# A change to a kernel

A Trainium2 kernel in raw Bass. Each change is traced through the code before it is run; then its result is given, and at the end why.

## The inputs

From the reference program:

~~~python
D_MODEL = 1024
BATCH = 1
SEQ = 512
DEPTH = 1
ATTN_HEADS = 8
ATTN_HEAD_DIM = 64
ATTN_WIDTH = ATTN_HEADS * ATTN_HEAD_DIM
HGRN_HEADS = 8
HGRN_HEAD_DIM = 64
HGRN_WIDTH = HGRN_HEADS * HGRN_HEAD_DIM
MIX_WIDTH = ATTN_WIDTH + HGRN_WIDTH
IN_SIZES = (ATTN_WIDTH, ATTN_WIDTH, ATTN_WIDTH, HGRN_WIDTH, HGRN_WIDTH, HGRN_WIDTH, HGRN_WIDTH)
IN_WIDTH = sum(IN_SIZES)
MOBA_BLOCK = 256
MOBA_TOPK = 3
Q_BLOCK = 64
HGRN_CHUNK = 64
N_BUCKETS = 32
MAX_DISTANCE = 128
N_GROUPS = 4
EXPERTS_PER_GROUP = 4
N_EXPERTS = N_GROUPS * EXPERTS_PER_GROUP
EXPERT_TOPK = 2
D_EXPERT = 512
LN_EPS = 1e-5
RMS_EPS = 1e-6
DEEPNORM_ALPHA = (2.0 * DEPTH) ** 0.25
DEEPNORM_BETA = (8.0 * DEPTH) ** -0.25
kernel_name = 'hybrid_moba_hgrn2_hiermoe_deepnorm'
_drawn_inputs = setup_inputs
def setup_inputs(seed: int = 0) -> dict:
    key = jax.random.key(seed)
    ks = jax.random.split(key, 20)
    f32 = jnp.float32
    nrm = lambda k, shape: jax.random.normal(k, shape, f32)
    beta = DEEPNORM_BETA
    col_scale = jnp.concatenate([jnp.full((s,), sc, f32) for s, sc in
                                 zip(IN_SIZES, (1.0, 1.0, beta, 1.0, 1.0, beta, 1.0))])
    return {
        'x': nrm(ks[0], (BATCH, SEQ, D_MODEL)),
        'w_in': nrm(ks[1], (DEPTH, D_MODEL, IN_WIDTH)) * D_MODEL ** -0.5 * col_scale,
        't5_bias': nrm(ks[2], (N_BUCKETS, ATTN_HEADS)) * 0.5,
        'hgrn_lb_logits': nrm(ks[3], (DEPTH + 1, HGRN_WIDTH)) * 0.5,
        'hgrn_norm_w': 1.0 + 0.01 * nrm(ks[4], (DEPTH, HGRN_WIDTH)),
        'w_o': nrm(ks[5], (DEPTH, MIX_WIDTH, D_MODEL)) * MIX_WIDTH ** -0.5 * beta,
        'ln1_g': 1.0 + 0.01 * nrm(ks[6], (DEPTH, D_MODEL)),
        'ln1_b': 0.01 * nrm(ks[7], (DEPTH, D_MODEL)),
        'w_group': nrm(ks[8], (DEPTH, D_MODEL, N_GROUPS)) * D_MODEL ** -0.5,
        'b_group': 0.01 * nrm(ks[9], (DEPTH, N_GROUPS)),
        'w_expert': nrm(ks[10], (DEPTH, N_GROUPS, D_MODEL, EXPERTS_PER_GROUP)) * D_MODEL ** -0.5,
        'b_expert': 0.01 * nrm(ks[11], (DEPTH, N_GROUPS, EXPERTS_PER_GROUP)),
        'w_gate': nrm(ks[12], (DEPTH, N_EXPERTS, D_MODEL, D_EXPERT)) * D_MODEL ** -0.5,
        'w_up': nrm(ks[13], (DEPTH, N_EXPERTS, D_MODEL, D_EXPERT)) * D_MODEL ** -0.5,
        'w_down': nrm(ks[14], (DEPTH, N_EXPERTS, D_EXPERT, D_MODEL)) * D_EXPERT ** -0.5 * beta,
        'ln2_g': 1.0 + 0.01 * nrm(ks[15], (DEPTH, D_MODEL)),
        'ln2_b': 0.01 * nrm(ks[16], (DEPTH, D_MODEL)),
    }
def setup_inputs(seed=0):
    import zlib
    import numpy as np
    out = dict(_drawn_inputs(seed))
    spreads = {}
    factors = {'t5_bias': 3.17,
     'hgrn_lb_logits': 2.69,
     'hgrn_norm_w': 8.0,
     'ln1_g': 4.435,
     'ln1_b': 4.144,
     'b_group': 8.0,
     'b_expert': 8.0,
     'ln2_g': 5.722,
     'ln2_b': 5.715}
    for name, (base, spread) in spreads.items():
        noise = np.random.default_rng([zlib.crc32(name.encode()), seed]).standard_normal(out[name].shape)
        drawn = base * np.exp(spread * noise) if base else spread * noise
        out[name] = jnp.asarray(drawn.astype(out[name].dtype))
    for name, factor in factors.items():
        out[name] = (out[name] * factor).astype(out[name].dtype)
    return out
~~~

## The kernel

This version passes the check below. Parts that the changes do not touch are left out, as marked.

~~~python
import math
from contextlib import ExitStack
import numpy as np
import concourse.bass as bass
from concourse import mybir
F32 = mybir.dt.float32
F32R = mybir.dt.float32r
BF16 = mybir.dt.bfloat16
I32 = mybir.dt.int32
U32 = mybir.dt.uint32
ALU = mybir.AluOpType
ACT = mybir.ActivationFunctionType
AX = mybir.AxisListType
P = 128
SEQ, D, WIDTH, HEADS, DH = 512, 1024, 512, 8, 64
T = SEQ // P
KD = D // P
PAIRS = HEADS // 2
CH = 64
NCH = SEQ // CH
# ... lines 21 to 25 left out
SCALE = DH ** -0.5
# ... lines 27 to 35 left out
RING = 12
# ... lines 37 to 57 left out
def shape_constants():
# ... lines 59 to 62 left out
    s, t = np.arange(P)[:, None] % CH, np.arange(CH)[None, :]
# ... lines 64 to 66 left out
    c[:, C_SCAN:C_SCAN + SEQ] = (np.arange(SEQ) % CH != 0)[None]
# ... lines 68 to 87 left out
def build(nc, t, out):
    with ExitStack() as ctx:
        def sb(name, shape, dt=F32):
            return ctx.enter_context(nc.sbuf_tensor(name, shape, dt))
        def sem(name):
            return ctx.enter_context(nc.semaphore(name))
# ... lines 94 to 98 left out
        strip_dram = nc.dram_tensor("strip_dram", (HEADS, STRIP), F32).ap()
# ... lines 100 to 119 left out
        def flat(slot):
            return ring[:, slot, :]
        x_tok = ring[:, 10:12, :].rearrange("p a (b d) -> p (a b) d", d=D)
        hq = flat(3).rearrange("p (a s) -> p a s", a=PAIRS)
        hk = flat(4).rearrange("p (a s) -> p a s", a=PAIRS)
        hb = flat(5).rearrange("p (a s) -> p a s", a=PAIRS)
        wlev = [flat(n).rearrange("p (a s) -> p a s", a=PAIRS) for n in LEVEL_SLOTS]
        qe = flat(8).rearrange("p (a s) -> p a s", a=PAIRS)
        logf = flat(9).rearrange("p (a s) -> p a s", a=PAIRS)
# ... lines 129 to 133 left out
        state = misc[:, 0:1024].rearrange("p (b a v) -> p b a v", b=2, a=PAIRS)
        gate = misc[:, 1024:3072].rearrange("p (i c) -> p i c", i=T)
        aq = flat(5).rearrange("p (a s) -> p a s", a=PAIRS)
        aq_hi, aq_lo = act_hi[:, 4:8, :], act_lo[:, 4:8, :]
        ak_hi = nc.alloc_sbuf_tensor_at("ak_hi", [P, PAIRS, SEQ], F32R, offset=ring_at + 6 * 4 * UNIT)
        ak_lo = nc.alloc_sbuf_tensor_at("ak_lo", [P, PAIRS, SEQ], F32R, offset=ring_at + 5 * 4 * UNIT)
# ... lines 140 to 142 left out
        qz = misc[:, 3072:5120].rearrange("p (a c h t) -> p a c h t", a=PAIRS, c=NCH, h=2)
        strip_sb = misc[0:HEADS, 3072:3072 + STRIP]
# ... lines 145 to 168 left out
        NU = HEADS * T
# ... lines 170 to 203 left out
        flast = small[:, 40:72].rearrange("p (a c) -> p a c", a=PAIRS)
# ... lines 205 to 235 left out
        psum = ctx.enter_context(nc.psum_tensor("psum", [P, 8, 512], F32))
# ... lines 237 to 246 left out
        s_w, s_qz, s_zero = sem("s_w"), sem("s_qz"), sem("s_zero")
        s_ket, s_ketok, s_kv, s_state = sem("s_ket"), sem("s_ketok"), sem("s_kv"), sem("s_state")
# ... lines 249 to 256 left out
        s_inter, s_rgated, s_mixr, s_flag = sem("s_inter"), sem("s_rgated"), sem("s_mixr"), sem("s_flag")
# ... lines 258 to 279 left out
        def bank(b, n=512):
            return psum[:, b, 0:n]
        def banks(b, n):
            return psum[:, b:b + n, :].rearrange("p b n -> p (b n)")
# ... lines 284 to 289 left out
        def _(sp):
# ... lines 291 to 333 left out
            for h in range(HEADS):
# ... lines 335 to 337 left out
            def expert_unit(m, e_g, e_d, slot):
                kind, half = m
                src, e = {"g": (wg, e_g), "u": (wu, e_g), "d": (wd, e_d)}[kind]
                sp.dma_start(ring[:, slot, :], src[bass.ds(e, 1), :, half * UNIT:(half + 1) * UNIT].rearrange("a p n -> (a p) n")).then_inc(s_raw[slot], 16)
# ... lines 342 to 352 left out
            def keep_sum(i, rows):
                sp.dma_start(acc_dram[rows * P:(rows + 1) * P, :], x1_out[:, i, :]).then_inc(s_acc, 16)
# ... lines 355 to 423 left out
            for half in range(2):
                sp.wait_ge(s_finlast, half + 1)
                cols = slice(half * D // 2, (half + 1) * D // 2)
# ... lines 427 to 430 left out
        def _(pool):
            pool.wait_ge(s_small, 16 * 3)
            pool.wait_ge(s_scan, PAIRS)
            b_ch = hb.rearrange("p a (c s) -> p (a c) s", s=CH)
            pool.tensor_tensor(wlev[1].rearrange("p a (c s) -> p (a c) s", s=CH), b_ch,
                               b_ch[:, :, CH - 1:CH].broadcast_to((P, PAIRS * NCH, CH)), ALU.subtract).then_inc(s_d, 1)
            for l, m in enumerate(LEVELS):
                if l == 1:
                    pool.wait_ge(s_ket, T)
                elif l >= 2:
                    pool.wait_ge(s_prod, 4 * (l - 2) + 8)
                src = hb.rearrange("p a (n s) -> p (a n) s", s=2 * m)
                pool.tensor_tensor(wlev[l].rearrange("p a (n s) -> p (a n) s", s=2 * m), src,
                                   src[:, :, m - 1:m].broadcast_to((P, SEQ * PAIRS // (2 * m), 2 * m)),
# ... lines 445 to 523 left out
        def _(pe):
            def three(dst, lh, ll, rh, rl, first, last, done=None):
                pe.matmul(dst, lh, rh, start=first, stop=False, skip_group_check=True)
                pe.matmul(dst, lh, rl, start=False, stop=False, skip_group_check=True)
                return pe.matmul(dst, ll, rh, start=False, stop=last, skip_group_check=True)
            def keep_warm(n, b, operand=ident):
                half = operand.bitcast(BF16)
                for _ in range(n):
                    pe.matmul(psum[:, b, 0:2 * P], half[:, 0:P], half, start=True, stop=True, skip_group_check=True)
# ... lines 533 to 535 left out
            def x_transpose(k):
                if k >= 4:
                    pe.wait_ge(s_xtlo, k - 3)
                for i in range(T):
                    last = pe.transpose(psum[:, 4 + k % 4, i * P:(i + 1) * P], x_tok[:, i, k * P:(k + 1) * P], ident)
# ... lines 541 to 545 left out
            def first_unit():
                for k in range(4):
# ... lines 548 to 551 left out
                    pe.wait_ge(s_xtlo, k + 1)
                    pe.wait_ge(s_lofirst, k + 1)
                    for j in range(4):
                        ws = slice(k * WIDTH + j * P, k * WIDTH + (j + 1) * P)
                        ins = three(bank(j), w_hi[:, 0, ws], w_lo[:, 0, ws], act_hi[:, k, :], act_lo[:, k, :], k == 0, False)
                ins.then_inc(s_used, 1)
            def project(n):
                by_channel = BLOCKS[n] in (0, 1, 3, 4)
                for h in range(2):
                    u = 2 * n + h
                    if u == 0:
                        first_unit()
                        continue
                    pe.wait_ge(s_lo, u + 1)
                    w = u % WBUF
                    if u == 1:
                        pe.wait_ge(s_xtlo, KD)
                    for j in range(4):
                        if h == 0 and n >= 1:
                            pe.wait_ge(s_evac, 4 * (n - 1) + j + 1)
                        for kk in range(4):
                            k = 4 * half_of(u) + kk
                            ws = slice(kk * WIDTH + j * P, kk * WIDTH + (j + 1) * P)
                            wr_ = slice(kk * WIDTH, (kk + 1) * WIDTH)
                            ts = slice(j * P, (j + 1) * P)
                            first, last = h == 0 and kk == 0, h == 1 and kk == 3
                            if by_channel:
                                ins = three(bank(j), w_hi[:, w, ws], w_lo[:, w, ws], act_hi[:, k, :], act_lo[:, k, :], first, last)
                            else:
                                ins = three(bank(j), act_hi[:, k, ts], act_lo[:, k, ts], w_hi[:, w, wr_], w_lo[:, w, wr_], first, last)
                            if kk == 3 and j == 3:
                                ins.then_inc(s_used, 1)
                            elif kk == 3 and h == 1:
                                ins.then_inc(s_bank, 1)
                            between(u, 4 * j + kk)
            def key_transpose(i):
                if i == 0:
                    pe.wait_ge(s_ke, 1)
                    pe.wait_ge(s_stripsb, 2)
                if i >= 2:
                    pe.wait_ge(s_ketok, i - 1)
                for a in range(PAIRS):
                    last = pe.transpose(psum[:, 6 + i % 2, a * P:(a + 1) * P], wlev[1][:, a, i * P:(i + 1) * P], ident)
                last.then_inc(s_ket, 1)
            def diagonal(q):
                pg, par = q // 2, q % 2
                rows = slice(64 * par, 64 * par + 64)
                if q == 0:
                    pe.wait_ge(s_evac, 8)
                    pe.wait_ge(s_kk, PAIRS)
                if q >= 2:
                    pe.wait_ge(s_copied, q - 1)
                for hh2 in range(2):
                    a = 2 * pg + hh2
                    for c in range(NCH):
                        cs = slice(c * CH, (c + 1) * CH)
                        o = psum[64 * (c % 2):64 * (c % 2) + 64, 4 + q % 2, hh2 * 256 + (c // 2) * CH:hh2 * 256 + (c // 2 + 1) * CH]
                        last = pe.matmul(o, hk[rows, a, cs], hq[rows, a, cs], start=(hh2 == 0 and c < 2), stop=True, skip_group_check=True)
                last.then_inc(s_prod, 1)
            def products(g):
                lev, a = g // 4 - 1, g % 4
                pe.wait_ge(s_copied, max(g - 3, 4))
                if g == 4:
                    pe.wait_ge(s_ketok, T)
                pe.wait_ge(s_w, lev + 1)
                pe.wait_ge(s_qz, 8 * lev + 2 * a + 2)
                for c in range(NCH):
                    o = psum[64 * (c % 2):64 * (c % 2) + 64, 4 + g % 4, (c // 2) * CH:(c // 2 + 1) * CH]
                    last = pe.matmul(o, wlev[lev][:, a, c * CH:(c + 1) * CH], qz[:, a, c, :, :].rearrange("p h t -> p (h t)"),
                                     start=(c < 2), stop=True, skip_group_check=True)
                last.then_inc(s_prod, 1)
            def key_values(c):
                rows = slice(64 * (c % 2), 64 * (c % 2) + 64)
                if c == 0:
                    pe.wait_ge(s_copied, GROUPS)
                    pe.wait_ge(s_evac, 12)
                if c >= 2:
                    pe.wait_ge(s_state, c - 1)
                for h in range(HEADS):
                    out_rows, hs = slice(64 * (h % 2), 64 * (h % 2) + 64), slice(h * DH, (h + 1) * DH)
# ... lines 632 to 651 stand in the diff
                    for c in range(2):
                        rows = slice(64 * c, 64 * c + 64)
                        at = (a % 2) * 256 + i * CH
                        last = pe.matmul(psum[rows, 4 + i % 2, h * DH:(h + 1) * DH], amat[rows, 2 * (a // 2) + par, at:at + CH],
                                         hv[rows, i, h * DH:(h + 1) * DH], start=False, stop=(h == HEADS - 1), skip_group_check=True)
                last.then_inc(s_av, 1)
            def between(u, slot):
                if u == 2 and slot == 0:
                    pe.wait_ge(s_tab, 32)
                    pe.wait_ge(s_flag, 1)
                    pe.matmul(psum[0:HEADS, 7, 0:512], tab, hot[:, 0:512], start=True, stop=True).then_inc(s_strip, 1)
                    pe.matmul(psum[0:HEADS, 6, 0:P], tab, hot[:, 512:STRIP], start=True, stop=True).then_inc(s_strip, 1)
                elif u == 4 and slot in (1, 3, 5, 7):
                    key_transpose(slot // 2)
                elif u == 4 and slot in (8, 10, 12, 14):
                    diagonal((slot - 8) // 2)
                elif 5 <= u <= 10 and slot % 8 == 2:
                    for g in range(2):
                        products(4 * (u - 4) + slot // 8 * 2 + g)
                elif u in (11, 12):
                    c0 = 4 * (u - 11)
                    if slot == 0:
# ... lines 674 to 693 stand in the diff
                project(n)
            pe.wait_ge(s_rgated, T)
            def scores(n):
                h, i = unit(n)
                if n >= 2:
                    pe.wait_ge(s_logit, n)
                if i == 0:
                    pe.wait_ge(s_qklo, PAIRS + h // 2 + 1)
                qs, ks = slice(i * P, (i + 1) * P), slice(0, P * (i + 1))
                passes = [(aq_hi, ak_hi), (aq_hi, ak_lo), (aq_lo, ak_hi)]
                for m, (q, k) in enumerate(passes):
                    for par in range(2):
                        rows = slice(64 * par, 64 * par + 64)
                        last = pe.matmul(psum[:, 4 + par, ks], q[rows, h // 2, qs], k[rows, h // 2, ks], start=(m == 0), stop=(m == 2),
                                         skip_group_check=True)
                        if m == 2:
                            last.then_inc(s_score, 1)
            def probs_t(n):
                h, i = unit(n)
                if n >= 2:
                    pe.wait_ge(s_ptsb, n - 1)
                if i == 2:
                    keep_warm(5, 6 + n % 2)
                pe.wait_ge(s_prob, n + 1)
                for j in range(i + 1):
                    last = pe.transpose(psum[:, 6 + n % 2, j * P:(j + 1) * P], p_buf(h, i)[:, j * P:(j + 1) * P], ident)
                last.then_inc(s_pt, 1)
            def values(n):
                h, i = unit(n)
                pe.wait_ge(s_ptsb, n + 1)
                if n == 0:
                    pe.wait_ge(s_qklo, 2 * PAIRS)
                for j in range(i + 1):
                    last = pe.matmul(psum[:, i, h * DH:(h + 1) * DH], pt_buf(h, i)[:, j * P:(j + 1) * P], av[:, j, h * DH:(h + 1) * DH],
                                     start=(j == 0), stop=(j == i), skip_group_check=True)
                last.then_inc(s_pv, 1)
            def mix_transpose(n):
                k = (4 + n) % KD
                src = mix_r if k >= 4 else mix_a
                pe.wait_ge(s_mixr, T)
                if n < 2:
                    pe.wait_ge(s_logit, NU)
                elif n < 4:
                    pe.wait_ge(s_ptsb, NU)
                else:
                    pe.wait_ge(s_mixa, T)
                for i in range(T):
                    last = pe.transpose(psum[:, (4 + n) % 8, i * P:(i + 1) * P], src[:, i, (k % 4) * P:(k % 4 + 1) * P], ident)
                last.then_inc(s_mixt, 1)
            for n in range(0, NU + 4, 2):
                if n == 2:
                    keep_warm(12, 6)
                if n < NU:
                    scores(n)
                if n == NU:
                    mix_transpose(0)
                    mix_transpose(1)
                if 2 <= n < 6:
                    pe.wait_ge(s_qklo, 2 * PAIRS)
                    if n == 2:
                        pe.wait_ge(s_router, 2)
                        pe.matmul(psum[:, 3, 0:2 * KD * NL], ones, wg_b.rearrange("p r k n -> p (r k n)"), start=True, stop=True).then_inc(s_wsum, 1)
                    keep_warm(10, 2)
                if n == 10:
                    pe.wait_ge(s_router, 5)
                for n2 in (n - 4, n - 3):
                    if 0 <= n2 < NU:
                        values(n2)
                for n2 in (n - 2, n - 1):
                    if 0 <= n2 < NU:
                        probs_t(n2)
            mix_transpose(2)
            mix_transpose(3)
            def y_transpose(i, chunks=range(KD)):
                pe.wait_ge(s_res, 2 * i + 1 + chunks[-1] // 4)
                for k in chunks:
                    last = pe.transpose(psum[:, 2 * i + k // 4, (k % 4) * P:(k % 4 + 1) * P], x_res[:, i, k * P:(k + 1) * P], ident)
                last.then_inc(s_x1t, 1)
            def logit_parts(i, chunks=range(KD)):
                pe.wait_ge(s_x1tsb, i + 1 + (i == T - 1 and chunks[-1] >= 4))
                for k in chunks:
                    g = k % 4
                    last = pe.matmul(psum[32 * g:32 * g + 32, 2 * i, 0:P], w_cent[:, k, :], yt[:, i, k, :], start=(k < 4), stop=(k >= 4),
                                     skip_group_check=True)
                if chunks[-1] == KD - 1:
                    last.then_inc(s_part, 1)
            def logits(i):
                pe.wait_ge(s_logt, i + 1)
                pe.matmul(psum[:, 2 * i + 1, 0:NL], logit_t[:, i, :], cst[:, C_FOLD:C_FOLD + NL], start=True, stop=True,
                          skip_group_check=True).then_inc(s_logits, 1)
            def wo_part(q, i, half):
                u = WIN_UNITS + q
                w = u % WBUF
                ts = slice(i * P, (i + 1) * P)
                pe.wait_ge(s_lo, u + 1)
                for kk in range(2):
                    k = (4 + 2 * q + kk) % KD
                    ws = slice(kk * D + half * 512, kk * D + half * 512 + 512)
# ... lines 792 to 839 left out
            for gap in range(1, T + 1):
                last = pe.matmul(psum[:, 7, gap * NE:(T + 1) * NE], ones_b[:, :], msk_b[:, 0:(T + 1 - gap) * NE], start=(gap == 1), stop=False,
                                 skip_group_check=True)
            last = pe.matmul(psum[:, 7, 0:T * NE], tri_b[:, :], msk_b[:, :], start=False, stop=True, skip_group_check=True)
            last.then_inc(s_pos, 1)
            pe.wait_ge(s_rec, 1)
            def placed(e):
                pe.wait_ge(s_onehot, e + 1)
                for i in range(T):
                    last = pe.matmul(psum[:, (5, 3, 6, 6)[e], 2 * e:2 * e + 2], one_hot[e][:, i * P:(i + 1) * P], record[:, i, e, :],
                                     start=(i == 0), stop=(i == T - 1), skip_group_check=True)
# ... lines 851 to 853 left out
            def transpose_x(e, b, first=False):
# ... lines 855 to 857 left out
                for k in range(KD):
                    last = pe.transpose(psum[:, k // 4, (k % 4) * P:(k % 4 + 1) * P], xg[:, b, k::KD], ident)
                last.then_inc(s_et, 1)
            def in_unit(dst, b, half, v0, j):
                pe.wait_ge(s_lo, MIX_UNITS + v0 + 1 + 12 * j)
                w = v0 % WBUF
                for kk in range(4):
                    k = 4 * half + kk
                    xs = slice(k * P, (k + 1) * P)
                    ws = slice(kk * DE, (kk + 1) * DE)
                    last = three(bank(dst), e_hi[:, b, xs], e_lo[:, b, xs], w_hi[:, w, ws], w_lo[:, w, ws], k == 0, k == KD - 1)
                last.then_inc(s_used, 1)
            def transpose_h(s):
                pe.wait_ge(s_h, s)
                for c in range(4):
                    last = pe.transpose(psum[:, 4, c * P:(c + 1) * P], hh[:, c::4], ident)
                last.then_inc(s_ht, 1)
            def down_unit(half, v0, j):
                pe.wait_ge(s_lo, MIX_UNITS + v0 + 1 + 12 * j)
                w = v0 % WBUF
                for cc in range(2):
                    c = 2 * half + cc
                    hs = slice(c * P, (c + 1) * P)
                    for dhalf in range(2):
                        ws = slice(cc * D + dhalf * 512, cc * D + dhalf * 512 + 512)
# ... lines 883 to 904 left out
            for half in range(2):
                for k in range(4 * half, 4 * half + 4):
                    last = pe.transpose(psum[:, half, (k % 4) * P:(k % 4 + 1) * P], xg[:, 0, k::KD], ident)
# ... lines 908 to 932 left out
            for dhalf in range(2):
                for c in range(4):
# ... lines 935 to 937 left out
                    hs, ws = slice(c * P, (c + 1) * P), slice((c % 2) * D + dhalf * 512, (c % 2) * D + dhalf * 512 + 512)
                    last = three(bank(5 + dhalf), h_hi[:, hs], h_lo[:, hs], w_hi[:, w, ws], w_lo[:, w, ws], c == 0, c == 3)
                last.then_inc(s_ylast, 1)
            with pe.If(over > 0):
                pe.wait_ge(s_ylo, 2)
                with pe.Fori(0, ROUNDS * NE) as i:
                    pe.wait_ge(s_ov["xg"], 16 * i + 16)
                    for k in range(KD):
                        last = pe.transpose(psum[:, k // 4, (k % 4) * P:(k % 4 + 1) * P], xg[:, 0, k::KD], ident)
# ... lines 947 to 955 left out
                    for c in range(4):
                        last = pe.transpose(psum[:, 4, c * P:(c + 1) * P], hh[:, c::4], ident)
# ... lines 958 to 968 left out
            for half in range(2):
                pe.wait_ge(s_ylo, half + 1)
                for i in range(T):
                    to = bank(last_bank(half, i))
                    pe.matmul(to, hot_last[:, i * P:(i + 1) * P], y_hi[:, half, :], start=True, stop=False, skip_group_check=True)
                    ins = pe.matmul(to, hot_last[:, i * P:(i + 1) * P], y_lo[:, half, :], start=False, stop=(i < T - 1), skip_group_check=True)
# ... lines 975 to 977 left out
            for half in range(2):
                ins = pe.matmul(bank(last_bank(half, T - 1)), ident, f_x1[:, T - 1, 512 * half:512 * half + 512], start=False, stop=True, skip_group_check=True)
            ins.then_inc(s_comb, 1)
        @block.scalar
        def _(act):
# ... lines 983 to 1006 left out
            for k in range(4):
                x_hi(k)
                act.wait_ge(s_piece[k], 16)
                part = slice(k * WIDTH, (k + 1) * WIDTH)
# ... lines 1011 to 1018 left out
            for j in range(4):
                bank_done(0, j)
                act.activation(qe[:, j, :], bank(j), ACT.Sigmoid).then_inc(s_evac, 1)
            act.wait_ge(s_evac, 4)
            act.wait_ge(s_lbready, 2)
            for a in range(PAIRS):
                act.activation(logf[:, a, :], qe[:, a, :], ACT.Ln, scale=oml[:, a:a + 1], bias=lb[:, a:a + 1]).then_inc(s_lnf, 1)
            hi(4)
            for half in range(2):
                act.wait_ge(s_strip, half + 1)
                n = 512 if half == 0 else P
                act.activation(strip_sb[:, 512 * half:512 * half + n], psum[0:HEADS, 7 - half, 0:n], ACT.Copy, scale=-1.0).then_inc(s_stripsb, 1)
            hi(5)
            act.wait_ge(s_kk, PAIRS)
            act.wait_ge(s_lnf, PAIRS + 1)
            act.wait_ge(s_scan, PAIRS)
            act.activation(flat(8), flat(5), ACT.Exp).then_inc(s_eb, 1)
            act.activation(flast, hb[:, :, CH - 1::CH], ACT.Exp).then_inc(s_eb, 1)
# ... lines 1037 to 1084 left out
            for a in range(PAIRS):
# ... lines 1086 to 1089 left out
            for a in range(PAIRS):
# ... lines 1091 to 1097 left out
            def pt_copy(n):
# ... lines 1099 to 1102 left out
                act.activation(pt_buf(h, i), psum[:, 6 + n % 2, 0:P * (i + 1)], ACT.Copy).then_inc(s_ptsb, 1)
# ... lines 1104 to 1124 left out
            def ehi(v0, j):
                slot = (v0 + 3) % RING
                before = 1 + v0 // RING + (MIX_UNITS // MIX_RING - (slot == 0) if slot < MIX_RING else 0)
                act.wait_ge(s_raw[slot], 16 * before + 16 * j)
                act.wait_ge(s_used, MIX_UNITS + v0 - WBUF + 1 + 12 * j)
                act.activation(w_hi[:, v0 % WBUF, :], ring[:, slot, :], ACT.Copy).then_inc(s_hi, 1)
# ... lines 1131 to 1140 left out
            def logit_copy(i):
                act.wait_ge(s_part, i + 1)
                act.activation(logit_t[:, i, :], psum[:, 2 * i, 0:P], ACT.Copy).then_inc(s_logt, 1)
# ... lines 1144 to 1248 left out
        def _(dve):
# ... lines 1250 to 1267 left out
            for k in range(4):
# ... lines 1269 to 1273 left out
                part = slice(k * WIDTH, (k + 1) * WIDTH)
# ... lines 1275 to 1293 left out
            for a in range(PAIRS):
                dve.wait_ge(s_evac, a + 1)
                dve.wait_ge(s_lbready, 2)
                dve.tensor_scalar(hk[:, a, :], qe[:, a, :], noml[:, a:a + 1], oml[:, a:a + 1], ALU.mult, ALU.add).then_inc(s_kk, 1)
            lo(4)
            for a in range(PAIRS):
# ... lines 1300 to 1306 left out
            dve.wait_ge(s_kk, PAIRS)
# ... lines 1308 to 1314 left out
            def decayed_queries(l, a):
# ... lines 1316 to 1319 left out
                for par in range(2):
                    rows = slice(64 * par, 64 * par + 64)
                    right = lambda f: f[rows, a, :].rearrange("p (c n s) -> p c n s", c=NCH, s=2 * m)[:, :, :, m:2 * m]
                    dve.tensor_tensor(qz[rows, a, :, par, :].rearrange("p c (n t) -> p c n t", t=m), right(wlev[l]), right(hq), ALU.mult).then_inc(s_qz, 1)
            def keep(g):
# ... lines 1325 to 1328 left out
                if g < 4:
                    dst = amat[:, g, :].rearrange("p (n t) -> p n t", t=CH)
                    dve.copy_predicated(dst, mask.rearrange("p (a t) -> p a t", a=1).broadcast_to((P, 8, CH)),
                                        bank(4 + g % 2).rearrange("p (n t) -> p n t", t=CH)).then_inc(s_copied, 1)
# ... lines 1333 to 1335 left out
                mask = mask.rearrange("p (a b t) -> p a b t", a=1, t=2 * m)[:, :, :, m:2 * m].broadcast_to((P, T, CH // (2 * m), m))
# ... lines 1337 to 1341 left out
            def advance(c):
# ... lines 1343 to 1346 left out
                else:
                    dve.wait_ge(s_inter, c)
                    dve.wait_ge(s_state, c)
                    dve.wait_ge(s_st2, c)
                for hh2 in range(2):
                    rows = slice(64 * hh2, 64 * hh2 + 64)
                    now, nxt = state[rows, c % 2, :, rows], state[rows, (c + 1) % 2, :, rows]
                    dec = flast[rows, :, c:c + 1].broadcast_to((64, PAIRS, 64))
                    dve.tensor_tensor(nxt, now, dec, ALU.mult).then_inc(s_st1, 1)
                for hh2 in range(2):
                    rows = slice(64 * hh2, 64 * hh2 + 64)
                    nxt = state[rows, (c + 1) % 2, :, rows]
                    kv = bank(6 + c % 2).rearrange("p (a v) -> p a v", a=PAIRS)[rows, :, rows]
# ... lines 1360 to 1363 left out
                ins.then_inc(s_state, 1)
            def gated(i):
                dve.wait_ge(s_sq, i + 1)
                dve.tensor_reduce(ms[:, 8 * i:8 * i + 8], sq.rearrange("p (h v) -> p h v", v=DH), AX.X, ALU.add).then_inc(s_ms, 1)
# ... lines 1368 to 1373 left out
            for a in range(PAIRS):
# ... lines 1375 to 1408 left out
            dve.tensor_scalar(ms, ms, 1.0 / DH, RMS_EPS, ALU.mult, ALU.add).then_inc(s_ms, 1)
            for a in range(PAIRS):
# ... lines 1411 to 1419 left out
            for i in range(T):
                dve.wait_ge(s_rgated, i + 1)
                scale = rs[:, 8 * i:8 * i + 8].rearrange("p (h a) -> p h a", a=1).broadcast_to((P, HEADS, DH))
                r_i = mix_r[:, i, :].rearrange("p (h v) -> p h v", v=DH)
                dve.tensor_tensor(r_i, r_i, scale, ALU.mult).then_inc(s_mixr, 1)
            for a in range(PAIRS):
                dve.wait_ge(s_qkhi, PAIRS + a + 1)
                dve.wait_ge(s_qklo, a + 1)
                dve.tensor_tensor(ak_lo[:, a, :], bank(a), ak_hi[:, a, :].bitcast(F32), ALU.subtract).then_inc(s_qklo, 1)
            dve.wait_ge(s_strips, 16 * HEADS)
            def centred_router():
                dve.wait_ge(s_wsum, 1)
                for r in range(2):
                    part = psum[:, 3, r * KD * NL:(r + 1) * KD * NL].rearrange("p (k n) -> p n k", k=KD)
# ... lines 1434 to 1439 left out
            for n in range(NU):
# ... lines 1441 to 1447 left out
                dve.tensor_tensor_reduce(p_buf(h, i), psum[:, 4 + n % 2, 0:w], strips[:, h, SEQ - w:SEQ], 1.0, 3.0e38,
# ... lines 1449 to 1451 left out
            def mix_scaled(i):
                dve.wait_ge(s_pv, NU - 2 * T + 2 * i + 2)
                scale = prec.rearrange("p (h i a) -> p i h a", i=T, a=1)[:, i, :, :].broadcast_to((P, HEADS, DH))
                dve.tensor_tensor(mix_a[:, i, :].rearrange("p (h v) -> p h v", v=DH), bank(i).rearrange("p (h v) -> p h v", v=DH),
# ... lines 1456 to 1472 left out
            def elo(v0, j):
                slot = (v0 + 3) % RING
                dve.wait_ge(s_hi, MIX_UNITS + v0 + 1 + 12 * j)
                dve.wait_ge(s_used, MIX_UNITS + v0 - WBUF + 1 + 12 * j)
                dve.tensor_tensor(w_lo[:, v0 % WBUF, :], ring[:, slot, :], w_hi[:, v0 % WBUF, :].bitcast(F32), ALU.subtract).then_inc(s_lo, 1)
# ... lines 1478 to 1498 left out
            def logits_of(i):
                dve.wait_ge(s_logits, i + 1)
                return dve.scalar_tensor_tensor(out=r_l[:, i, :], in0=psum[:, 2 * i + 1, 0:NL], scalar=rstd[:, i:i + 1],
# ... lines 1502 to 1545 left out
            pos = psum[:, 7, 0:T * NE].rearrange("p (i e) -> p i e", i=T)
# ... lines 1547 to 1552 left out
            def slots_of(e0, e1, bank_no):
                dve.wait_ge(s_placed, e1)
                dve.tensor_copy(first[:, e0:e1, :].rearrange("p e r -> p (e r)"), psum[:, bank_no, 2 * e0:2 * e1]).then_inc(s_slots, 1)
# ... lines 1556 to 1578 left out
            def overflow():
                link(dve.tensor_reduce(r_cnt, psum[:, 7, T * NE:(T + 1) * NE], AX.X, ALU.max))
# ... lines 1581 to 1626 left out
            def last_lo(part):
                v0 = 6 * NE - 1
                cols = slice(part * D, (part + 1) * D)
# ... lines 1630 to 1695 left out
            for half in range(2):
                xs = slice(512 * half, 512 * half + 512)
                y = f_out[:, T - 1, xs]
                dve.scalar_tensor_tensor(out=y, in0=y, scalar=rstd[:, T - 1:T], in1=f_b[:, xs], op0=ALU.mult, op1=ALU.add).then_inc(s_finlast, 1)
SHAPES = {
    "x": (SEQ, D), "w_in": (D, 7 * WIDTH), "t5_bias": (N_BUCKETS, HEADS), "hgrn_lb_logits": (2, WIDTH), "hgrn_norm_w": (1, WIDTH),
# ... lines 1702 to 1718 left out
~~~

## The check

Each version is built for the chip and then run in the instruction-level simulator with its race detector on. The run must end, and the outputs must be finite and agree with the reference within bounds. A version can fail by a data race, a semaphore race, a deadlock, NaN or inf, wrong values, a read of memory that it has not written, or a refusal by the build. The simulator fills memory that was never written with NaN and refuses most reads of bytes that still belong to an earlier tile.

## Change 1, to the kernel above

~~~diff
--- before.py
+++ after.py
@@ -632,20 +632,21 @@
                     last = pe.matmul(psum[out_rows, 6 + c % 2, hs], ke_tok[rows, c // 2, hs], hv[rows, c // 2, hs],
                                      start=(h < 2), stop=True, skip_group_check=True)
                 last.then_inc(s_kv, 1)
-            def from_state(c):
-                rows, i = slice(64 * (c % 2), 64 * (c % 2) + 64), c // 2
-                if c == 0:
+            def from_states(i):
+                if i == 0:
                     pe.wait_ge(s_copied, GROUPS)
                     pe.wait_ge(s_qe, 1)
                     pe.wait_ge(s_zero, 1)
-                else:
-                    pe.wait_ge(s_state, c)
-                if c % 2 == 0 and i >= 2:
+                pe.wait_ge(s_state, 2 * i + 1)
+                if i >= 2:
                     pe.wait_ge(s_rgated, i - 1)
                 for a in range(PAIRS):
-                    last = pe.matmul(psum[rows, 4 + i % 2, a * P:(a + 1) * P], qe[:, a, c * CH:(c + 1) * CH],
-                                     state[:, c % 2, a, :], start=(a == 0), stop=False, skip_group_check=True)
-                last.then_inc(s_inter, 1)
+                    for c in (2 * i, 2 * i + 1):
+                        rows = slice(64 * (c % 2), 64 * (c % 2) + 64)
+                        last = pe.matmul(psum[rows, 4 + i % 2, a * P:(a + 1) * P], qe[:, a, c * CH:(c + 1) * CH],
+                                         state[:, c % 2, a, :], start=(a == 0), stop=False, skip_group_check=True)
+                        if a == PAIRS - 1:
+                            last.then_inc(s_inter, 1)
             def from_chunk(i):
                 for h in range(HEADS):
                     a, par = h // 2, h % 2
@@ -674,20 +675,16 @@
                         key_values(c0)
                     elif slot == 2:
                         key_values(c0 + 1)
-                    elif slot == 3:
-                        from_state(c0)
                     elif slot == 5:
-                        from_state(c0 + 1)
+                        from_states(c0 // 2)
                     elif slot == 6:
                         from_chunk(c0 // 2)
                     elif slot == 7:
                         key_values(c0 + 2)
                     elif slot == 9 and u == 11:
                         key_values(c0 + 3)
-                    elif slot == 10:
-                        from_state(c0 + 2)
                     elif slot == 13:
-                        from_state(c0 + 3)
+                        from_states(c0 // 2 + 1)
                     elif slot == 14:
                         from_chunk(c0 // 2 + 1)
             for n in range(len(BLOCKS)):
~~~

### Trace

1. The diff, in order.
   - Hunk 1 replaces `from_state(c)` with `from_states(i)`, covering c = 2i and c = 2i+1. It touches PSUM bank 4 + i%2, `qe`, both `state` buffers, and waits on s_copied, s_qe, s_zero, s_state and s_rgated. It increments s_inter twice per call.
   - Hunk 2 changes `between`. In u = 11 and 12, slots 3 and 10 lose their calls, and slots 5 and 13 call `from_states(c0 // 2)` and `from_states(c0 // 2 + 1)`.

2. Call coverage. u = 11 has c0 = 0, which gives i = 0 at slot 5 and i = 1 at slot 13. u = 12 has c0 = 4, which gives i = 2 and i = 3. All eight chunks are covered once and s_inter ends at 8, as before. The names `from_state(...)` printed in `between` are all replaced.

3. Is each state written before it is read? `advance(c)` reads `state[..., c % 2, ...]`, writes `(c + 1) % 2` and increments s_state once, so s_state = c+1 means the state for chunk c+1 is present.
   - i = 0: chunk 0 reads buffer 0, the cleared one, and `pe.wait_ge(s_zero, 1)` stays. Chunk 1 reads buffer 1, written by `advance(0)`; `pe.wait_ge(s_state, 2 * i + 1)` asks for 1.
   - i = 1: the wait is 3, so `advance(2)` has filled buffer 1 for chunk 3. Buffer 0 holds chunk 2 from `advance(1)`.
   - i = 3: the wait is 7, so `advance(6)` is done and both buffers are current.
   `advance` writes only the diagonal blocks `[rows, ..., rows]`. The off-diagonal blocks depend on the clearing behind s_zero, whose lines are left out. The same wait precedes the first read of both buffers.

4. Can `advance` overwrite the even chunk's state while it is still needed? By the time PE passes s_state >= 2i+1, DVE may already be at `advance(2i+1)`, which writes buffer 0, the one chunk 2i reads. It has `dve.wait_ge(s_inter, c)` with c = 2i+1.
   - i = 0: `advance(1)` needs s_inter 1. That increment sits on the matmul a = 3, c = 0. With the new loop the order is (a0,c0), (a0,c1), ..., (a3,c0), (a3,c1). All four chunk-0 matmuls are issued at or before the one that increments. The Trainium skill's TensorE page states that matmuls start and complete in program order, so 1 means all chunk-0 reads are finished.
   - (a3,c1) may still run. It reads buffer 1, which `advance(1)` only reads.
   - `advance(2)` overwrites buffer 1 and needs s_inter 2, on (a3,c1), the last reader.
   - i = 2: `advance(4)` needs 4, given by i = 1. `advance(5)` needs 5, on (a3,c4). For i = 3, `advance(6)` needs 6, given by i = 2.
   The overwrite is ordered in every trip.

5. Could merging create a cycle? The wait for 2i+1 now comes before chunk 2i's increment. `advance(2i)` asks for s_inter >= 2i only, supplied by call i-1. For c = 0 the branch is left out, but the `else` arm holding the s_inter wait does not apply to it.
   PE sequence for u = 11:
   - kv(0), kv(1).
   - `from_states(0)` waits for state 1, from `advance(0)`; s_inter becomes 2.
   - `from_chunk(0)`.
   - kv(2) waits for state 1.
   - kv(3) waits for state 2, from `advance(1)`, which needs inter 1 and has 2.
   - `from_states(1)` waits for state 3, from `advance(2)`, which needs inter 2; s_inter becomes 4.
   For u = 12:
   - kv(4) waits for state 3.
   - kv(5) waits for state 4, from `advance(3)`, inter 3, held.
   - `from_states(2)` waits for state 5, from `advance(4)`, inter 4, held.
   - kv(6) waits for state 5.
   - `from_states(3)` waits for state 7. `advance(5)` and `advance(6)` need inter 5 and 6, both held.
   The printed chain is acyclic.

6. What is delayed? The waits at slots 5 and 13 have the same thresholds that the odd calls had there. Only the even increments move, from slot 3 to 5 and from 10 to 13. PE waits inside those gaps are the s_evac waits of `project` at u = 12: slot 4 (value 22) and slot 12 (value 24). A cycle would need the evacuation of block 5, bank 1 to stand behind `advance(5)` on DVE, which needs s_inter 5. The same holds for something behind s_inter 7 before slot 12. The DVE order and the evacuating engine for block 5 are in left-out lines. Nothing printed puts the evacuation there; this stays a small open risk. At u = 11, h is 1, so `project` has no s_evac wait.

7. Does interleaving two half-bank groups spoil the written-bits? At a = 0, chunk 2i starts on rows 0-63 (quadrants 0, 1) and chunk 2i+1 on rows 64-127 (quadrants 2, 3) of the same bank. The Trainium skill's PSUM page gives a `first_mm` clear as the bank times the quadrants written, so the second start leaves the first group's bits alone. For a = 1..3 `start` is False on new columns `a * P:(a + 1) * P`: the bits are clear and the matmul overwrites. `from_chunk(i)` then adds with `start=False` on bits set by all eight matmuls. The finite result is unchanged.

8. Two TensorE writers in one bank. Both use all 128 partitions of `qe` and `state` as contraction and differ only in output half, so they are one row tile and two column tiles. The row-tile hazard of that PSUM page does not arise. Shapes are 128 x 64 stationary and 128 x 128 moving, exactly the old operands.

9. Reuse of banks 4 and 5. Bank 4 for i = 2 was last filled by i = 0 and is released by s_rgated 1; the new `if i >= 2` waits for i-1 = 1. For i = 3 the value is 2. The odd chunk follows the same wait on the same queue. For i = 0 and 1, `pe.wait_ge(s_copied, GROUPS)` remains ahead of both. Can s_rgated 1 arrive? It follows `from_chunk(0)`, issued at u = 11 slot 6, long before u = 12 slot 5. `from_chunk(1)` still follows both chunks 2 and 3, as it did.

10. Semaphore identity. In the printed code s_inter has PE as its only incrementer, with two ordered increments per call, and s_state comes from `advance` alone. No wait can be met by an alternative increment. Other waiters on s_inter, if any, are left out; they see the same eight values in the same chunk order.

11. Weighing. The riskiest new access is chunk 2i's read of buffer 0 after `advance(2i)` has run, with `advance(2i+1)` ready to overwrite it. `dve.wait_ge(s_inter, c)` closes it, because the even increment is on the last even matmul. The next risk is the half-bank interleave, which the quadrant rule closes. The remaining doubt is the unseen evacuation order of block 5. The forecast is that the version will pass.

Verdict before the run: it passes the check (chance of passing: 91 in 100).

### Result

The version passed the check. It also gave the right result on a Trainium2 chip.

## Why change 1 passed

A near version failed with a data race:

~~~text
PsumBankConflict: PSUM bank conflict (core 0): PE WRITE(psum) and the earlier PE WRITE(psum) both use PSUM bank 4, partitions 0-31, and nothing orders them: the earlier instruction is PE instruction #891 and engine PE is only synchronized with PE instructions through #847. PSUM collision: two Tensor Engine matmuls from different row tiles (stationary operands at SBUF partitions 0 and 64, tiling mode 64x64) write the same PSUM bank quadrant (partitions 0-63 and 0-63) without ordering. The PE array runs different row tiles of one tiling mode concurrently; on trn2 this is NRT error 1004 (PSUM_COLLISION) at 4 or more fp32 columns per matmul and silently wrong sums at 1-2 columns.
[cut]
~~~

From that version to this one (the hunks that bear on the fault; 2 others are left out):

~~~diff
--- before.py
+++ after.py
@@ -633,19 +633,19 @@
                                      start=(h < 2), stop=True, skip_group_check=True)
                 last.then_inc(s_kv, 1)
-            def from_state(c):
-                rows, i = slice(64 * (c % 2), 64 * (c % 2) + 64), c // 2
-                if c == 0:
+            def from_states(i):
+                if i == 0:
                     pe.wait_ge(s_copied, GROUPS)
                     pe.wait_ge(s_qe, 1)
                     pe.wait_ge(s_zero, 1)
-                else:
-                    pe.wait_ge(s_state, c)
-                if c % 2 == 0 and i >= 2:
+                pe.wait_ge(s_state, 2 * i + 1)
+                if i >= 2:
                     pe.wait_ge(s_rgated, i - 1)
-                for h in range(HEADS):
-                    a, own = h // 2, slice(64 * (h % 2), 64 * (h % 2) + 64)
-                    last = pe.matmul(psum[rows, 4 + i % 2, h * DH:(h + 1) * DH], qe[own, a, c * CH:(c + 1) * CH],
-                                     state[own, c % 2, a, own], start=(h == 0), stop=False, skip_group_check=True)
-                last.then_inc(s_inter, 1)
+                for a in range(PAIRS):
+                    for c in (2 * i, 2 * i + 1):
+                        rows = slice(64 * (c % 2), 64 * (c % 2) + 64)
+                        last = pe.matmul(psum[rows, 4 + i % 2, a * P:(a + 1) * P], qe[:, a, c * CH:(c + 1) * CH],
+                                         state[:, c % 2, a, :], start=(a == 0), stop=False, skip_group_check=True)
+                        if a == PAIRS - 1:
+                            last.then_inc(s_inter, 1)
             def from_chunk(i):
                 for h in range(HEADS):
~~~

The easiest place to break is PSUM bank 4 or 5, where the matmuls of `from_states` follow one another on PE with no wait between them. The near version split each pair by head. `qe[own, a, ...]` and `state[own, c % 2, a, own]` start at partition 0 for even `h` and 64 for odd `h`, while both write the same `psum[rows, 4 + i % 2, ...]`. Its message names this shape: stationary operands at 0 and 64, tiling mode 64x64, both writing partitions 0-63 of bank 4. The pair is likely two neighbouring heads of an even chunk; the message gives only #891. The rule is in the message and on the Trainium skill's PSUM page: different row tiles of one tiling mode must not write one bank and quadrant unordered.

This version contracts over all partitions with `qe[:, a, ...]` and `state[:, c % 2, a, :]`, so there is one row tile. The interleaved chunks differ only in output half, and each `start` clears its own quadrants. In `from_chunk` the row tile follows the output half.

The full contraction needs zeros off the diagonal of `state`. `pe.wait_ge(s_zero, 1)` guards the clearing, whose lines are left out. Overwriting is held by `dve.wait_ge(s_inter, c)`: the count 2i+1 comes on the last matmul of chunk 2i.

The trace in hindsight. The forecast was right. Step 8 decided it: both writers take all 128 partitions as contraction, so the row-tile hazard does not arise, which is the near version's fault. Step 4 closes the overwrite and step 7 the bits. Recounted: eight s_inter increments, s_state waits of 1, 3, 5 and 7, and s_evac 22 before slot 4 and 24 before slot 12 at u = 12. Step 3 rested on the left-out clearing behind s_zero, step 5 on the c = 0 arm of `advance`, step 6 on the evacuation order of block 5, and step 10 on other s_inter waiters. The pass settles in the simulator that the values are right and no cycle exists; the chip run gave the right result too.

To carry over. When matmuls into one PSUM bank are regrouped or split by head, list for each the start partition of the stationary operand, the tiling mode and the output quadrants: different row tiles of one tiling mode must not meet in one bank and quadrant unordered. If the contraction spans both halves instead, check that the off-diagonal blocks are zero and that each buffer's release sits on its last reader.
